# A change to a kernel

A Trainium2 kernel in Tile for eight cores. Each change is traced through the code before it is run; then its result is given, and at the end why.

## The inputs

From the reference program:

~~~python
D_MODEL = 1024
BATCH = 1
SEQ = 512
DEPTH = 2
GRID_W = 64
MEM_LEN = 256
HEAD_DIM = 64
NA_HEADS = 6
NA_WIDTH = NA_HEADS * HEAD_DIM
HY_WIDTH = 256
DIL_HEADS = 6
DIL_WIDTH = DIL_HEADS * HEAD_DIM
MIX_WIDTH = NA_WIDTH + HY_WIDTH + DIL_WIDTH
IN_COLS = 3 * MIX_WIDTH
NA_ROWS = 8
NA_COLS = 16
HY_SHORT = 3
HY_BANDS = 16
HY_EMB = 2 * HY_BANDS + 1
HY_FILTER_W = 64
HY_SHORT_DECAY_PCT = 0.3
HY_LONG_DECAY_PCT = 1.5
HY_TARGET = 1e-2
DIL_CONFIGS = ((128, 1), (512, 4), (2048, 16))
T5_BUCKETS = 32
T5_MAX_DIST = 1024
XA_HEADS = 4
XA_HEAD_DIM = D_MODEL // XA_HEADS
FFN_HIDDEN = 2816
RMS_EPS = 1e-6
NEG_INF = -1e30
FFN1_PRE, FFN1_POST, MIX_PRE, MIX_GROUP, MIX_POST, XA_PRE, XA_MEM, XA_POST, FFN2_PRE, FFN2_POST = range(10)
N_NORMS = 10
kernel_name = "hybrid_natten_hyena_dilated_encoder"
~~~

The reference program's inputs, by name, type and shape, before any split over the cores:

~~~text
x: bfloat16 [1, 512, 1024]
mem: bfloat16 [1, 256, 1024]
norm_g: bfloat16 [2, 10, 1024]
w_in: bfloat16 [2, 1024, 3072]
w_out: bfloat16 [2, 1024, 1024]
na_rpb: bfloat16 [2, 6, 15, 31]
t5_table: bfloat16 [32, 6]
hy_conv_w: bfloat16 [2, 3, 768]
hy_conv_b: bfloat16 [2, 768]
hy_f_w1: bfloat16 [2, 33, 64]
hy_f_b1: bfloat16 [2, 64]
hy_f_w2: bfloat16 [2, 64, 64]
hy_f_b2: bfloat16 [2, 64]
hy_f_w3: bfloat16 [2, 64, 64]
hy_f_b3: bfloat16 [2, 64]
hy_f_w4: bfloat16 [2, 64, 512]
hy_freq: bfloat16 [2, 64]
hy_decay: bfloat16 [2, 512]
hy_skip: bfloat16 [2, 256]
xa_wq: bfloat16 [2, 1024, 1024]
xa_wkv: bfloat16 [2, 1024, 2048]
xa_wo: bfloat16 [2, 1024, 1024]
ffn_w_in: bfloat16 [2, 2, 1024, 5632]
ffn_w_out: bfloat16 [2, 2, 2816, 1024]
~~~

## The kernel

This version passes the check below. Parts that the changes do not touch are left out, as marked.

~~~python
import math
import ml_dtypes
import numpy as np
import concourse.bass as bass
from concourse import mybir
F32 = mybir.dt.float32
BF = mybir.dt.bfloat16
AF = mybir.ActivationFunctionType
ALU = mybir.AluOpType
AX = mybir.AxisListType
GROUPS = [list(range(8))]
ALL = ("core_a", "core_b", "hbm")
NEG = -1e30
EPS = 1e-6
L = 512
# ... lines 16 to 28 left out
def _constants():
# ... lines 30 to 39 left out
    C, S = np.cos(ang), np.sin(ang)
# ... lines 41 to 43 left out
    tl = np.linspace(0.0, 1.0, L, dtype=np.float32)[:, None]
# ... lines 45 to 69 left out
def kernel(tc, ins, outs):
    nc = tc.nc
    out = outs[0]
    pid = nc.partition_id()
    cst = {k: nc.inline_tensor(v, name="c_" + k) for k, v in _constants().items()}
    ENG = mybir.EngineType
    with (
# ... lines 77 to 79 left out
        tc.psum_pool(name="ps", bufs=1) as pp,
    ):
# ... lines 82 to 85 left out
        def mm(name="mm"):
            return pp.tile([128, 512], F32, name=name, tag="mm", bufs=5)
        def sm(name="sm"):
            return pp.tile([128, 512], F32, name=name, tag="sm", bufs=1)
        def tpt(shape, dt=BF):
            return pp.tile(shape, dt, name="tp", tag="tp", bufs=2)
        xb = [cp.tile([128, 256], BF, name="xb%d" % a) for a in range(2)]
        def load_x(a):
            xsrc = ins["x"][0]
            ld(xb[a][:], bass.AP(tensor=xsrc.tensor, offset=xsrc.offset + a * 32 * 1024, ap=[[256, 4], [1024, 32], [1, 256]]))
        ng = ins["norm_g"]
        gv = {}
        def load_g(l, *ns):
            for n in ns:
                t = sp.tile([128, 256], BF, name="gv", tag="gv", bufs=8)
                src = ng[l, n:n + 1, :]
                ld(t[:], bass.AP(tensor=src.tensor, offset=src.offset, ap=[[256, 4], [0, 32], [1, 256]]))
                gv[l, n] = t
        load_x(0)
        pair = cp.tile([128, 128], F32, name="pair")
        ld(pair[:], cst["pair"][:, :])
        load_g(0, 0)
        load_x(1)
        idfl = cp.tile([128, 256], BF, name="idfl")
        ld(idfl[:], cst["idfl"][:, :])
        ident, flip = idfl[:, 0:128], idfl[:, 128:256]
        def load_wi(l, i, gate=False):
# ... lines 113 to 116 left out
            for part in range(2):
                for gu in range(2):
                    for h in range(2):
                        k0 = h * 4 + part * 2
                        ld(wi[:, k0:k0 + 2, gu * 352:(gu + 1) * 352],
                           wsrc[:, k0:k0 + 2, bass.ds(pid * 352 + gu * 2816, 352)])
            return wi
        def load_wo(l, i):
            wo = wp.tile([128, 3, 1024], BF, name="wo", tag="wo", bufs=2)
            src = ins["ffn_w_out"][l, i]
            for m, R in enumerate((128, 128, 96)):
                for c in range(2):
                    ld(wo[0:R, m, c * 512:(c + 1) * 512], src[m * 128:m * 128 + R, c * 512:(c + 1) * 512])
# ... lines 130 to 132 left out
        def load_mix(l):
            wm = wp.tile([128, 8, 480], BF, name="wm", tag="wm", bufs=1)
            src = ins["w_in"][l].rearrange("(kt p) c -> p kt c", p=128)
            offa = pid * 64 + ((pid + 2) // 8) * 1536
            offb = (pid // 2) * 64 + 2048
            for base, dst in ((384, 128), (0, 0)):
                ld(wm[:, :, dst:dst + 64], src[:, :, bass.ds(offa + base, 64)])
                ld(wm[:, :, dst + 64:dst + 128], src[:, :, bass.ds(offb + base, 64)])
            for w in range(3):
                ld(wm[:, :, 256 + w * 32:288 + w * 32], src[:, :, bass.ds(pid * 32 + 1152 + w * 256, 32)])
            ld(wm[:, :, 352:416], src[:, :, bass.ds(offa + 768, 64)])
            ld(wm[:, :, 416:480], src[:, :, bass.ds(offb + 768, 64)])
            return wm
        def load_sq(late, name, src):
            w = late.tile([128, 8, 1024], BF, name=name, tag=name, bufs=1)
            s = src.rearrange("(kt p) c -> p kt c", p=128)
# ... lines 149 to 153 left out
        def send(o, i, **kw):
            s = CC["sems"].pop(0)
            inc = CC["cc"].remote_dma_broadcast_einops(o, i, remote_sem=s, **kw)
            CC["cc"].wait_inc(s, inc, acquire=[o])
        def collective(outs_, n):
            CC["ctx"] = tc.collective(replica_groups=GROUPS, shared_outs=outs_, sems=n)
            CC["cc"] = CC["ctx"].__enter__()
            CC["sems"] = list(CC["cc"].sems)
        def end_collective():
# ... lines 163 to 174 stand in the diff
            st = pp.tile([128, 1], F32, name="st", tag="sm", bufs=1)
            nc.tensor.matmul(st[:], lhsT=pair[:], rhs=ss[:], start=True, stop=True)
            if fine == 2:
                yield 0.4, 0.22
            e = sp.tile([128, 1], F32, name="e")
            nc.vector.tensor_scalar(out=e[:], in0=st[:], scalar1=EPS, scalar2=None, op0=ALU.add)
# ... lines 181 to 194 stand in the diff
                yield
            yield from rpow(ss, rb := [], fine)
            r = rb[0]
            if fine:
                yield 0.9, 0
            d = X[a] if dst is None else dst
            nc.vector.scalar_tensor_tensor(out=d[:], in0=fg[:], scalar=r[:], in1=res[a][:], op0=ALU.mult, op1=ALU.add)
            res[a] = X[a]
        def pre_steps(a, l, n, box, fine=1):
            ss = sp.tile([128, 1], F32, name="ss")
            junk = sp.tile([128, 256], BF, name="junk")
            nc.vector.scalar_tensor_tensor(out=junk[:], in0=res[a][:], scalar=1.0 / 1024, in1=res[a][:], op0=ALU.mult, op1=ALU.mult, accum_out=ss[:])
            if fine == 2:
                yield 0.98, 0
            xg = sp.tile([128, 256], F32, name="xg", tag="fg", bufs=2)
            nc.vector.tensor_tensor(out=xg[:], in0=res[a][:], in1=gv[l, n][:], op=ALU.mult)
            if fine < 2:
                yield
            yield from rpow(ss, rb := [], fine)
            r = rb[0]
            if fine:
                yield 0.9, 0
            u = sp.tile([128, 256], BF, name="u", tag="u", bufs=2)
            nc.vector.tensor_scalar(out=u[:], in0=xg[:], scalar1=r[:], scalar2=None, op0=ALU.mult)
            yield 0.42, 0
            box.append(transpose2(u, nc.vector.tensor_copy))
        def transpose2(u, copy):
            tp = tpt([128, 2, 128])
            for j in range(2):
                nc.tensor.transpose(tp[:, j, :], u[:, j * 128:(j + 1) * 128], ident)
            uT = sp.tile([128, 2, 128], BF, name="uT", tag="uT", bufs=3)
            copy(out=uT[:], in_=tp[:])
            return uT
        def pre_gather(a, l, n, ev, fine=0):
            box = []
            yield from pre_steps(a, l, n, box, fine)
            send(ev[a][:], box[0][:].rearrange("p a b -> p (a b)"), repeat="R p f -> S p R f")
        def evt(e, j, q):
            return e[:, :, j * 128 + q * 32:j * 128 + q * 32 + 32]
        def run(gen):
            for _ in gen or ():
                pass
        def merge(bulk, chain, at):
            for n, _ in enumerate(bulk):
                for _ in range(at.count(n)):
# ... lines 240 to 243 left out
        def both_steps(g0, g1, lag=0, rest_later=False):
            gens = [g0, g1]
            live = [True, True]
            for _ in range(lag):
                live[0] = live[0] and next(g0, "end") != "end"
                yield
            while live[0]:
                for k in range(2):
                    if live[k]:
                        live[k] = next(gens[k], "end") != "end"
                        yield
            if not rest_later:
                yield from g1
# ... lines 257 to 263 stand in the diff
                    if cost is None:
                        return
                t0 = max(t[k], free) if cost[1] else t[k]
                free = t0 + cost[1] if cost[1] else free
                t[k] = t0 + cost[0]
                mark[k] = cost[2] if len(cost) > 2 else None
        ROWS = (128, 128, 96)
        def ffn_bulk(a, ev, wts, recv, hooks={}):
            def hook(k):
                for f in hooks.get((a, k), ()):
                    f()
            wi, wo = wts
            hT = sp.tile([128, 3, 2, 8, 16], BF, name="hT", tag="hT", bufs=2)
            for m in range(3):
                R = ROWS[m]
                acc = mm("acc")
                for gu in range(2):
                    c0 = gu * 352 + m * 128
                    n = 0
                    for j in range(2):
                        for q in range(4):
                            nc.tensor.matmul(acc[0:R, gu * 256:gu * 256 + 256], lhsT=wi[:, q * 2 + j, c0:c0 + R],
                                             rhs=evt(ev[a], j, q), start=(n == 0), stop=(n == 7))
                            n += 1
                    yield
                    if gu == 1:
                        th = sp.tile([128, 256], F32, name="th")
                        nc.scalar.activation(out=th[0:R, :], in_=acc[0:R, 0:256], func=AF.Tanh, scale=0.5)
                        aa = sp.tile([128, 256], F32, name="a")
                        nc.vector.scalar_tensor_tensor(out=aa[0:R, :], in0=th[0:R, :], scalar=1.0, in1=acc[0:R, 0:256], op0=ALU.add, op1=ALU.mult)
                        nc.vector.tensor_tensor(
                            out=hT[0:R, m].rearrange("p t s i -> p s t i"),
                            in0=aa[0:R, :].rearrange("p (s t i) -> p s t i", s=8, t=2),
                            in1=acc[0:R, 256:512].rearrange("p (s t i) -> p s t i", s=8, t=2), op=ALU.mult)
                    hook("g%d" % (m * 2 + gu))
                    if gu == 1:
                        yield
            part = sp.tile([128, 8, 256], BF, name="part%d" % a, tag="part%d" % a, bufs=1)
            pv = part[:].rearrange("p (q t) d -> p q t d", t=2)
            os = []
            def out_mm(n, ms):
                dh, tt = n // 2, n % 2
                for m in ms:
                    R = ROWS[m]
                    nc.tensor.matmul(os[n][:], lhsT=hT[0:R, m, tt].rearrange("p s i -> p (s i)"),
                                     rhs=wo[0:R, m, dh * 512:(dh + 1) * 512], start=(m == 0), stop=(m == 2))
            for n in range(3):
                os.append(mm("o"))
                out_mm(n, (0, 1))
            yield
            for n in range(4):
                dh, tt = n // 2, n % 2
                if n == 3:
                    os.append(mm("o"))
                out_mm(n, (2,) if n < 3 else (0, 1, 2))
                dst = pv[:, 2 * dh:2 * dh + 2, tt, :]
                ov = os[n][:].rearrange("p (q d) -> p q d", q=2)
                if tt == 0:
                    nc.scalar.copy(out=dst, in_=ov)
                else:
                    nc.vector.tensor_copy(out=dst, in_=ov)
                hook("o%d" % n)
                if tt == 1:
                    send(recv[a][dh * 64:(dh + 1) * 64], part[:, 4 * dh:4 * dh + 4, :], rearrange="R (S i) m d -> S (m i) R d")
                yield
            hook("end")
        def ffn_sum(a, l, npost, recv, dst=None):
            f = mm("f")
            for r8 in range(8):
                nc.tensor.matmul(f[:, 0:256], lhsT=ident, rhs=recv[a][:, r8, :], start=(r8 == 0), stop=(r8 == 7))
            yield from post_steps(f, a, l, npost, 0.5, 0.25, dst, fine=1)
        def ffn_chain(a, l, npost, recv, nl, npre, ev):
            yield from ffn_sum(a, l, npost, recv)
            yield from pre_gather(a, nl, npre, ev, fine=1)
        WA, WB = [], []
        msk = cp.tile([128, 64], BF, name="msk")
        P = {}
        def bias_loads(pr):
# ... lines 342 to 351 left out
            T = [nc.dram_tensor("bias_tab%d" % l, [12, 15, 128], BF) for l in range(2)]
# ... lines 353 to 361 left out
        def bias_read():
            T = P["T"]
            for l in range(2):
                wa = cp.tile([128, 14, 64], BF, name="WA%d" % l)
                hd = T[l][bass.ds(pid, 1)]
# ... lines 367 to 370 left out
            hd = T[0][bass.ds(pid // 2 + 8, 1)]
# ... lines 372 to 415 left out
        def hy_loads2(pr):
# ... lines 417 to 436 left out
            for w in range(3):
                src = ins["hy_conv_w"][0, 0, bass.ds(pid * 32 + w * 256, 32)]
                ldp(cwb[w * 32:(w + 1) * 32].rearrange("p a b -> p (a b)").unsqueeze(2), bass.AP(tensor=src.tensor, offset=src.offset, ap=[[1, 32], [768, 6], [1, 1]]))
                src = ins["hy_conv_b"][0, bass.ds(pid * 32 + w * 256, 32)]
# ... lines 441 to 478 left out
        def hy_w4(pr):
            hd = pr.tile([128, 4, 2, 2, 32], F32, name="hyhd", tag="hyhd", bufs=1)
# ... lines 481 to 491 left out
        def hy_F():
            hs, sk = P["hs"], P["sk"]
            F = mm("Frs")
# ... lines 495 to 500 left out
            for l in range(2):
                fr = Fv[:, 0, :, l, :]
                fs = Fv[:, 1, :, l, :]
                for q in range(2):
                    nc.vector.scalar_tensor_tensor(out=G1[l][:, q], in0=fr, scalar=1.0 / 512, in1=sk[:, l, :].unsqueeze(1).broadcast_to([128, 4, 32]),
                                                   op0=ALU.mult, op1=ALU.add)
                    nc.scalar.mul(out=G2[l][:, q], in_=fs, mul=(-1.0 if q == 0 else 1.0) / 512)
        def mem_loads(pr):
            mb = pr.tile([128, 1024], BF, name="memb", bufs=1)
            src = ins["mem"][0]
            for c in range(2):
                ld(mb[:, c * 512:(c + 1) * 512], src[bass.ds((pid % 2) * 128, 128), c * 512:(c + 1) * 512])
# ... lines 513 to 518 left out
        def mem_norm(pr):
# ... lines 520 to 522 left out
            nc.scalar.activation(out=mn[:], in_=mb[:], func=AF.Square, scale=1.0 / 32, accum_out=ms[:])
            nc.vector.tensor_scalar(out=ms[:], in0=ms[:], scalar1=EPS, scalar2=None, op0=ALU.add)
            mr = pr.tile([128, 1], F32, name="memr", bufs=1)
            nc.gpsimd.tensor_tensor(out=mr[:], in0=ms[:], in1=mhalf[:, 0:1], op=ALU.pow)
            nc.vector.tensor_scalar(out=mn[:], in0=mb[:], scalar1=mr[:], scalar2=None, op0=ALU.mult)
            P["mn"] = mn
            P["mT"] = pr.tile([128, 8, 128], BF, name="memT", bufs=1)
        def mem_T(k):
            tp = pp.tile([128, 4, 128], BF, name="memtp", tag="tp", bufs=2)
            for kk in range(4):
                nc.tensor.transpose(tp[:, kk, :], P["mn"][:, (k + kk) * 128:(k + kk + 1) * 128], ident)
            nc.vector.tensor_copy(out=P["mT"][:, k:k + 4, :], in_=tp[:])
        mg1 = cp.tile([128, 8, 128], BF, name="memg1")
        def mem_g(pr, l):
            mg = pr.tile([128, 8, 128], BF, name="memg0", tag="memn", bufs=1) if l == 0 else mg1
            nc.gpsimd.tensor_tensor(out=mg[:], in0=P["mT"][:], in1=P["gm"][l][:].unsqueeze(2).broadcast_to([128, 8, 128]), op=ALU.mult)
            P["mg%d" % l] = mg
        def xa_tiles():
            k0 = wp.tile([128, 8, 704], BF, name="kt0", tag="wi", bufs=2)[:].rearrange("p a b -> p (a b)")
            k1 = wp.tile([128, 3, 1024], BF, name="kt1", tag="wo", bufs=2)[:].rearrange("p a b -> p (a b)")
            v = lambda t: t.rearrange("p (k c) -> p k c", k=8)
            return dict(wk=v(k0[:, 0:2048]), wv=v(k0[:, 2048:4096]), wq=v(k1[:, 0:2048]), qt=[v(k0[:, 4096:5120]), v(k1[:, 2048:3072])])
        def xa_loads(l, V):
            for nm, src, off in (("wq", ins["xa_wq"], 0), ("wk", ins["xa_wkv"], 0), ("wv", ins["xa_wkv"], 1024)):
                w = src[l].rearrange("(kt p) c -> p kt c", p=128)
                for k in range(0, 8, 2):
                    ld(V[nm][:, k:k + 2, :], w[:, k:k + 2, bass.ds((pid // 2) * 256 + off, 256)])
        def xa_wo_load(l, late, V):
            w = late.tile([128, 2, 1024], BF, name="wov", tag="wov", bufs=1)
            for c in range(2):
                for h in range(2):
                    ld(w[:, c, h * 512:(h + 1) * 512], ins["xa_wo"][l][bass.ds((pid // 2) * 256 + c * 128, 128), h * 512:(h + 1) * 512])
            V["wo"] = w
        def xa_q(V):
            for c in range(2):
                tp = pp.tile([128, 8, 128], BF, name="qtp", tag="tp", bufs=2)
                for k in range(8):
                    nc.tensor.transpose(tp[:, k, :], V["wq"][:, k, c * 128:(c + 1) * 128], ident)
                (nc.scalar.copy if c == 0 else nc.vector.tensor_copy)(out=V["qt"][c], in_=tp[:])
                yield
        def xa_k(l, V):
            o = mm("kps")
            for w in range(2):
                for c in range(2):
                    for k in range(8):
                        nc.tensor.matmul(o[:, (w * 2 + c) * 128:(w * 2 + c + 1) * 128], lhsT=V["wv" if w else "wk"][:, k, c * 128:(c + 1) * 128],
# ... lines 569 to 573 left out
            V.update(kT=kT, vT=vT)
        def xa_m(V):
            V["M"] = sp.tile([128, 8, 256], BF, name="xM", tag="part0", bufs=1)[:].rearrange("p a b -> p (a b)")[:, 0:1024]
            for h in range(2):
                o = mm("mps")
                for k in range(4):
                    for c in range(2):
                        nc.tensor.matmul(o[:, k * 128:(k + 1) * 128], lhsT=V["qt"][c][:, h * 4 + k, :], rhs=V["kT"][:, c, :], start=(c == 0), stop=(c == 1))
                (nc.scalar.copy if h == 0 else nc.vector.tensor_copy)(out=V["M"][:, h * 512:(h + 1) * 512], in_=o[:])
        def xa_v(V):
            V["V"] = sp.tile([128, 8, 256], BF, name="xV", tag="part1", bufs=1)[:].rearrange("p a b -> p (a b)")[:, 0:1024]
            for h in range(2):
                o = mm("vps")
# ... lines 587 to 594 stand in the diff
            for nm in ("kp", "qp", "vp", "hp"):
                t[nm] = mm(nm)
            return t
        def proj(a, ev, wm, T):
            for nm, c0, w in (("kp", 128, 128), ("qp", 0, 128), ("hp", 256, 96), ("vp", 352, 128)):
                n = 0
                dst = T[nm][0:w, :].rearrange("p (s a t) -> p s a t", s=8, a=2)[:, :, a, :]
                for j in range(2):
                    for q in range(4):
                        nc.tensor.matmul(dst, lhsT=wm[:, q * 2 + j, c0:c0 + w], rhs=evt(ev[a], j, q), start=(n == 0), stop=(n == 7))
                        n += 1
                yield
        def mix_core(l, T, hooks, yrA, yrB):
            def hook(k):
# ... lines 609 to 615 stand in the diff
            nc.gpsimd.memset(va[:, :, :, 64:65], 1.0)
            kT = sp.tile([128, 512], BF, name="kT", bufs=1)
            qT = sp.tile([128, 512], BF, name="qT", bufs=1)
            vT = sp.tile([128, 512], BF, name="vT", tag="vx", bufs=1)
            nc.scalar.copy(out=kT[:], in_=kp[:])
            nc.vector.tensor_scalar(out=qT[0:64, :], in0=qp[0:64, :], scalar1=-0.125, scalar2=None, op0=ALU.mult)
            nc.vector.tensor_scalar(out=qT[64:128, 0:256], in0=qp[64:128, bass.ds((pid % 2) * 256, 256)], scalar1=-0.125, scalar2=None, op0=ALU.mult)
            uc = sp.tile([128, 512], F32, name="uc", tag="uc", bufs=1)[0:96]
            H = {}
            def hy0():
                nc.vector.tensor_scalar(out=uc, in0=hp[0:96, :], scalar1=cw[:, l, 1:2], scalar2=cw[:, l, 3:4], op0=ALU.mult, op1=ALU.add)
                nc.vector.scalar_tensor_tensor(out=uc[:, 1:512], in0=hp[0:96, 0:511], scalar=cw[:, l, 0:1], in1=uc[:, 1:512], op0=ALU.mult, op1=ALU.add)
            def hy1():
                nc.vector.scalar_tensor_tensor(out=uc[:, 0:511], in0=hp[0:96, 1:512], scalar=cw[:, l, 2:3], in1=uc[:, 0:511], op0=ALU.mult, op1=ALU.add)
                z = sp.tile([64, 512], BF, name="z", bufs=1)
                nc.scalar.copy(out=z[32:64, :], in_=uc[64:96, :])
                nc.vector.tensor_tensor(out=z[0:32, :], in0=uc[32:64, :], in1=uc[0:32, :], op=ALU.mult)
                H["z"] = z
            def hy2():
                tz = pp.tile([128, 4, 64], BF, name="tz", tag="sm", bufs=1)
                for tt in range(4):
                    nc.tensor.transpose(tz[:, tt, :], H["z"][:, tt * 128:(tt + 1) * 128], ident[0:64, 0:64])
                zT = sp.tile([128, 4, 64], BF, name="zT", bufs=1)
                nc.vector.tensor_copy(out=zT[:], in_=tz[:])
                H["zT"] = zT
            def hy3():
                Z = pp.tile([128, 2, 4, 32], F32, name="Z", tag="sm", bufs=1)
                for q in range(2):
                    for ft in range(4):
                        for tt in range(4):
                            nc.tensor.matmul(Z[:, q, ft, :], lhsT=dft[:, q * 4 + tt, ft * 128:(ft + 1) * 128], rhs=H["zT"][:, tt, 0:32], start=(tt == 0), stop=(tt == 3))
                T1 = sp.tile([128, 2, 4, 32], F32, name="T1", tag="th")
                T2 = sp.tile([128, 2, 4, 32], F32, name="T2", tag="a")
                nc.vector.tensor_tensor(out=T1[:], in0=Z[:], in1=G1[l][:], op=ALU.mult)
                for q in range(2):
                    nc.vector.tensor_tensor(out=T2[:, q], in0=Z[:, 1 - q], in1=G2[l][:, q], op=ALU.mult)
                Y = sp.tile([128, 2, 4, 32], BF, name="Y", bufs=1)
                nc.vector.tensor_tensor(out=Y[:], in0=T1[:], in1=T2[:], op=ALU.add)
                H["Y"] = Y
            def hy4():
                yp = pp.tile([128, 4, 32], F32, name="yp", tag="sm", bufs=1)
# ... lines 657 to 666 stand in the diff
                b = hd * 64
                S = mm("S")
                Wt = BT["A", l] if hd == 0 else BT["B"]
                w0 = (384 - 128 * qi) if hd == 0 else 128 * (1 - qi)
                nc.tensor.matmul(S[:], lhsT=qT[b:b + 64, qi * 128:(qi + 1) * 128], rhs=kT[b:b + 64, :], start=True, stop=True)
                nm = sp.tile([128, 1], F32, name="nm", bufs=3)
                nc.vector.tensor_tensor_reduce(out=S[:], in0=S[:], in1=Wt[:].rearrange("p a b -> p (a b)")[:, w0:w0 + 512], scale=1.0, scalar=3e38,
                                               op0=ALU.add, op1=ALU.min, accum_out=nm[:])
                Pb = sp.tile([128, 512], BF, name="P", tag="P", bufs=3)
                nc.scalar.activation(out=Pb[:], in_=S[:], func=AF.Exp, bias=nm[:], scale=-1.0)
                U[un] = Pb
            def att_t(un):
                tp = tpt([128, 4, 128])
                for kt in range(4):
                    nc.tensor.transpose(tp[:, kt, :], U[un][:, kt * 128:(kt + 1) * 128], ident)
                PT = sp.tile([128, 4, 128], BF, name="PT", tag="PT", bufs=2)
                if un % 2 == 0:
                    nc.scalar.copy(out=PT[:], in_=tp[:])
                else:
                    nc.vector.tensor_copy(out=PT[:], in_=tp[:])
                U[un] = PT
            def att_v(un):
                hd = 0 if un < 4 else 1
                if un % 2 == 0:
                    U["ot"] = mm("ot")
                ov = U["ot"][0:64, 0:260].rearrange("p (s c) -> p s c", s=4)
                for s in range(2):
                    for kt in range(4):
                        nc.tensor.matmul(ov[:, (un % 2) * 2 + s, :], lhsT=U[un][:, kt, s * 64:(s + 1) * 64], rhs=va[:, kt, hd, :], start=(kt == 0), stop=(kt == 3))
                if un % 2 == 1:
# ... lines 697 to 703 stand in the diff
                tv = tpt([128, 4, 128])
                for kt in range(4):
                    nc.tensor.transpose(tv[:, kt, :], vT[:, kt * 128:(kt + 1) * 128], ident)
                nc.scalar.copy(out=va[:, :, :, 0:64], in_=tv[:].rearrange("p t (h c) -> p t h c", h=2))
            att_s(0)
            hy0()
            att_s(1)
            vprep()
            hy1()
            hook("u0")
# ... lines 714 to 717 left out
            hook("u1")
# ... lines 719 to 721 left out
            hook("u2")
# ... lines 723 to 725 left out
            att_s(4)
            hook("u3")
            att_t(3)
            att_v(2)
            att_s(5)
            att_t(4)
            att_v(3)
            att_t(5)
            att_v(4)
# ... lines 735 to 773 stand in the diff
                for q in range(4):
# ... lines 775 to 785 stand in the diff
            S = sq_mm(rows_lhs(box[0]), lambda k, q: Mx[:, 2 * q:2 * q + 2, k * 128:(k + 1) * 128])
            yield 1.85, 1.75
            nm = sp.tile([128, 1], F32, name="xnm")
            nc.vector.tensor_reduce(out=nm[:], in_=S[:, 0:256], axis=AX.X, op=ALU.max, negate=True)
            Pb = sp.tile([128, 256], BF, name="xP", tag="xr", bufs=2)
            den = sp.tile([128, 1], F32, name="xden")
            nc.scalar.activation(out=Pb[:], in_=S[:, 0:256], func=AF.Exp, bias=nm[:], accum_out=den[:])
            yield 0.95, 0
            rd = sp.tile([128, 1], F32, name="xrd")
            nc.vector.reciprocal(out=rd[:], in_=den[:])
            Pn = sp.tile([128, 256], BF, name="xPn", tag="xn", bufs=2)
            nc.vector.tensor_scalar(out=Pn[:], in0=Pb[:], scalar1=rd[:], scalar2=None, op0=ALU.mult)
            yield 0.38, 0
            PT = transpose2(Pn, nc.vector.tensor_copy)
            yield 0.6, 0.22, "f2"
            f = sq_mm(rows_lhs(PT), lambda k, q: Vx[:, k, q * 256:(q + 1) * 256])
            yield from post_steps(f, a, l, 7, 1.0, 1.0, fine=2)
            yield from pre_gather(a, l, 8, ev, fine=2)
        def load_gg(l):
            b = cp.tile([128, 8], BF, name="gg%d" % l)
# ... lines 806 to 821 left out
        W = {}
        gg = [load_gg(0), load_gg(1)]
        XV = [xa_tiles()]
        def loads_b():
            bias_write()
            W["wm"] = load_mix(0)
            bias_read()
            xa_loads(0, XV[0])
            dft_loads()
            load_g(0, 4, 5)
            W["f2"] = load_ffn(0, 1)
# ... lines 833 to 842 left out
        }
        late_ctx = tc.sbuf_pool(name="late", bufs=1, reuse_waits="tile")
        def open_late():
            prep_ctx.__exit__(None, None, None)
            W["late"] = late_ctx.__enter__()
            W["wout"] = load_sq(W["late"], "wout", ins["w_out"][0])
            xa_wo_load(0, W["late"], XV[0])
            load_g(0, 7, 8)
        M0 = {
# ... lines 852 to 859 stand in the diff
        def ffn_out(a):
            ob = sp.tile([128, 256], BF, name="ob", tag="u", bufs=2)
            yield from ffn_sum(a, 1, 9, recv, ob)
            send(evs[0][a][:], ob[:], repeat="R p f -> S p R f")
            dst = out[0].rearrange("(r a t) d -> a t r d", r=8, a=2)[a]
            for q in range(4):
                nc.sync.dma_start(out=dst[:, :, q * 256:(q + 1) * 256], in_=evs[0][a][q * 32:(q + 1) * 32])
        def proj_q(a, ev, wm, T, V):
            yield from proj(a, ev, wm, T)
            yield from xa_q(V)
        def mix_all(l, ev, hooks):
            nonlocal ms
            T = mix_tiles()
            heat(8 if l == 1 else 5)
            merge(proj_q(0, ev, W["wm"], T, XV[l]), CH[1], [0, 1, 2, 3])
            for f in hooks.get("pre", ()):
                f()
            if l == 1:
                W["f2"] = load_ffn(1, 1, gate=True)
                load_g(1, 4, 5, 7)
                xa_k(1, XV[1])
                bias_flip(1)
            run(proj(1, ev, W["wm"], T))
            ms.__exit__(None, None, None)
            def again():
# ... lines 885 to 898 stand in the diff
                nc.tensor.matmul(wt[:, 0:256], lhsT=xb[0][:, 0:128], rhs=xb[0][:], start=True, stop=True)
                yield
        def start():
            yield from both_steps(pre_gather(0, 0, 0, evs[0]), pre_gather(1, 0, 0, evs[0]), lag=1)
        wg = warm(30)
        for _ in range(3):
            next(wg)
        for _ in start():
            for _ in range(3):
                next(wg, None)
        run(wg)
        hy_loads2(pr)
        run(ffn_bulk(0, evs[0], (wi, wo), recv, F0))
        merge(ffn_bulk(1, evs[0], (wi, wo), recv, F0), ffn_chain(0, 0, 1, recv, 0, 2, evs[1]), FF)
        CH[1] = ffn_chain(1, 0, 1, recv, 0, 2, evs[1])
        def exp_table():
            t = sp.tile([128, 1], F32, name="et")
# ... lines 916 to 928 stand in the diff
            next(tl[1])
        merge(ffn_bulk(0, evs[0], W["f2"], recv), tl[1], [0, 1, 3, 4, 6, 7])
        XV.append(xa_tiles())
        merge(ffn_bulk(1, evs[0], W["f2"], recv), ffn_chain(0, 0, 9, recv, 1, 0, evs[1]), FF)
        xa_loads(1, XV[1])
        xa_wo_load(1, late, XV[1])
        heat(3)
# ... lines 936 to 946 stand in the diff
        merge(ffn_bulk(1, evs[1], W["f2"], recv), ffn_out(0), [3, 4, 6])
        heat(6)
        run(ffn_out(1))
        end_collective()
        ms.__exit__(None, None, None)
        late_ctx.__exit__(None, None, None)
~~~

## The check

Each version is built for the chip and then run in the instruction-level simulator with its race detector on. The run must end, and the outputs must be finite and agree with the reference within bounds. A version can fail by a data race, a semaphore race, a deadlock, NaN or inf, wrong values, a read of memory that it has not written, or a refusal by the build. The simulator fills memory that was never written with NaN and refuses most reads of bytes that still belong to an earlier tile. Tile gives a tile its slot at its first write; tiles of one tag take their slots in the order in which the code first writes them, while other ready work may be reordered; a deadlock over slots is found when the kernel is built. The race detector takes semaphore waits and drains, with what follows from them, as order. Queue order serves between TensorE's matmuls and transposes, except in the row-tile case below; on another engine it does not order a compute instruction's write after an earlier compute instruction's read, whatever the distance. It also counts as data races, when nothing orders them, two engines on one PSUM bank and 32-partition quadrant, reads included; two matmuls from different row tiles of one tiling mode into one bank and quadrant; and two Pool instructions in which different Q7 cores both read or both write the same 16 partitions, the cores being counted from each operand's start partition. A wait on an engine's compute instruction covers its earlier compute instructions. Most reads of SBUF or PSUM bytes last written under another tensor's name are refused, padding included.

## Change 1, to the kernel above

~~~diff
--- before.py
+++ after.py
@@ -163,12 +163,14 @@
             CC["ctx"].__exit__(None, None, None)
         evs = [[cp.tile([128, 8, 256], BF, name="ev%d%d" % (k, a)) for a in range(2)] for k in range(2)]
         recv = [cp.tile([128, 8, 256], BF, name="recv%d" % a) for a in range(2)]
-        yrA = cp.tile([64, 8, 96], BF, name="yrA")
+        yrA = cp.tile([64, 8, 64], BF, name="yrA")
+        yrH = cp.tile([64, 8, 32], BF, name="yrH")
         yrB = cp.tile([64, 8, 64], BF, name="yrB")
         Mx = cp.tile([128, 8, 1024], BF, name="Mx")
         Vx = cp.tile([128, 8, 1024], BF, name="Vx")
-        mhalf = cp.tile([128, 3], F32, name="mhalf")
+        mhalf = cp.tile([128, 4], F32, name="mhalf")
         nc.vector.memset(mhalf[:], -0.5)
+        mhalf4 = mhalf[:].rearrange("p (a b) -> p a b", a=2)
         X = [cp.tile([128, 256], F32, name="X%d" % a) for a in range(2)]
         res = [xb[0], xb[1]]
         def rpow(ss, box, fine):
@@ -181,14 +183,14 @@
             r = sp.tile([128, 1], F32, name="r")
             nc.gpsimd.tensor_tensor(out=r[:], in0=e[:], in1=mhalf[:, 0:1], op=ALU.pow)
             box.append(r)
-        def post_steps(f, a, l, n, fscale, gscale, dst=None, fine=1):
+        def post_steps(f, a, l, n, fscale, gscale, dst=None, fine=1, sums=True):
             ss = sp.tile([128, 1], F32, name="ss")
             junk = sp.tile([128, 256], BF, name="junk")
-            if fine == 2:
+            if fine == 2 and sums:
                 yield 1.9, 1.75
             nc.scalar.activation(out=junk[:], in_=f[:, 0:256], func=AF.Square, scale=fscale / 32.0, accum_out=ss[:])
             if fine == 2:
-                yield 0.45, 0
+                yield 0.45, 0, "st%d" % n
             fg = sp.tile([128, 256], F32, name="fg", tag="fg", bufs=2)
             nc.vector.scalar_tensor_tensor(out=fg[:], in0=f[:, 0:256], scalar=gscale, in1=gv[l, n][:], op0=ALU.mult, op1=ALU.mult)
             if fine < 2:
@@ -257,7 +259,7 @@
         def timed(g0, g1, lag):
             t, mark, free, done = [0.0, lag], [None, None], 0.0, set()
             while True:
-                k = int(t[1] < t[0] and (mark[1] is None or (mark[1] == "S" and "f2" in done)))
+                k = int(t[1] < t[0] and (mark[1] is None or (mark[1] == "S" and "st7" in done)))
                 cost = next((g0, g1)[k], None)
                 if k == 0:
                     done.add(mark[0])
@@ -587,8 +589,6 @@
                 for c in range(2):
                     nc.tensor.matmul(o[:], lhsT=V["vT"][:, c, :], rhs=V["wo"][:, c, h * 512:(h + 1) * 512], start=(c == 0), stop=(c == 1))
                 (nc.scalar.copy if h == 0 else nc.vector.tensor_copy)(out=V["V"][:, h * 512:(h + 1) * 512], in_=o[:])
-        def xa_send(V):
-            send(Mx[:], V["M"], repeat="R p f -> S p R f")
             send(Vx[:], V["V"], repeat="R p f -> S p R f")
         def mix_tiles():
             t = {}
@@ -609,7 +609,8 @@
                 for f in hooks.get(k, ()):
                     f()
             kp, qp, hp, vp = T["kp"], T["qp"], T["hp"], T["vp"]
-            ysA = sp.tile([64, 8, 96], BF, name="ysA", bufs=1)
+            ysA = sp.tile([64, 8, 64], BF, name="ysA", bufs=1)
+            ysH = sp.tile([64, 8, 32], BF, name="ysH", bufs=1)
             ysB = sp.tile([64, 8, 64], BF, name="ysB", bufs=1)
             nc.gpsimd.memset(ysB[:], 0.0)
             va = sp.tile([128, 4, 2, 65], BF, name="va", bufs=1)
@@ -657,10 +658,10 @@
                 for tt in range(4):
                     for n in range(8):
                         nc.tensor.matmul(yp[:, tt, :], lhsT=dft[:, 8 + n, tt * 128:(tt + 1) * 128], rhs=H["Y"][:, n // 4, n % 4, :], start=(n == 0), stop=(n == 7))
-                yv = ysA[:].rearrange("p (t h) c -> p t h c", h=2)
+                yv = ysH[:].rearrange("p (t h) c -> p t h c", h=2)
                 for h in range(2):
                     b = h * 64
-                    nc.vector.tensor_tensor(out=yv[:, :, h, 64:96], in0=yp[b:b + 64], in1=H["zT"][b:b + 64, :, 32:64], op=ALU.mult)
+                    nc.vector.tensor_tensor(out=yv[:, :, h, :], in0=yp[b:b + 64], in1=H["zT"][b:b + 64, :, 32:64], op=ALU.mult)
             U = {}
             def att_s(un):
                 hd, qi = (0, un) if un < 4 else (1, un - 4)
@@ -697,7 +698,7 @@
                     rc = sp.tile([64, 4], F32, name="rc")
                     nc.vector.reciprocal(out=rc[:], in_=ov[:, :, 64])
                     s0 = (un // 2) * 4
-                    dst = ysA[:, s0:s0 + 4, 0:64] if hd == 0 else ysB[:, bass.ds((pid % 2) * 4, 4), :]
+                    dst = ysA[:, s0:s0 + 4, :] if hd == 0 else ysB[:, bass.ds((pid % 2) * 4, 4), :]
                     nc.vector.tensor_tensor(out=dst, in0=ov[:, :, 0:64], in1=rc[:].unsqueeze(2).broadcast_to([64, 4, 64]), op=ALU.mult)
             def vprep():
                 nc.scalar.copy(out=vT[:], in_=vp[:])
@@ -735,39 +736,10 @@
             att_v(5)
             hook("pv")
             hook("manual")
+            send(yrH[:], ysH[:], rearrange="R p S f -> S p R f")
             send(yrA[:], ysA[:], rearrange="R p S f -> S p R f")
             send(yrB[:], ysB[:], rearrange="R p S f -> S p R f")
             hook("a2a")
-        def group_norm(yrA, yrB, gg, hook=None):
-            s4 = sp.tile([64, 4], F32, name="s4")
-            a384 = 1.0 / math.sqrt(384.0)
-            srcs = [(yrA[:, 0:6, 0:64], a384), (yrA[:, :, 64:96], 1.0 / 16), (yrA[:, 6:8, 0:64], a384), (yrB[:], a384)]
-            for q, (s, sc) in enumerate(srcs):
-                junk = sp.tile([128, 512], BF, name="junkg", bufs=1)[0:64].rearrange("p (a b) -> p a b", a=8)
-                jv = junk[:, 0:s.shape[1], 0:s.shape[2]]
-                if q in (0, 3):
-                    nc.scalar.activation(out=jv, in_=s, func=AF.Square, scale=sc, accum_out=s4[:, q:q + 1])
-                else:
-                    nc.vector.scalar_tensor_tensor(out=jv, in0=s, scalar=sc * sc, in1=s, op0=ALU.mult, op1=ALU.mult, accum_out=s4[:, q:q + 1])
-            nc.vector.tensor_tensor(out=s4[:, 2:3], in0=s4[:, 2:3], in1=s4[:, 3:4], op=ALU.add)
-            s3 = sp.tile([64, 3], F32, name="s3")
-            nc.vector.tensor_scalar(out=s3[:], in0=s4[:, 0:3], scalar1=EPS, scalar2=None, op0=ALU.add)
-            r3 = sp.tile([64, 3], F32, name="r3")
-            nc.gpsimd.tensor_tensor(out=r3[:], in0=s3[:], in1=mhalf[0:64, :], op=ALU.pow)
-            if hook:
-                hook()
-            yn = sp.tile([64, 16, 64], BF, name="yn", tag="uc", bufs=1)
-            nc.vector.tensor_scalar(out=yn[:, 0:6, :], in0=yrA[:, 0:6, 0:64], scalar1=r3[:, 0:1], scalar2=None, op0=ALU.mult)
-            nc.scalar.activation(out=yn[:, 6:10, :].rearrange("p a b -> p (a b)").rearrange("p (r c) -> p r c", r=8), in_=yrA[:, :, 64:96], func=AF.Copy, scale=r3[:, 1:2])
-            nc.vector.tensor_scalar(out=yn[:, 10:12, :], in0=yrA[:, 6:8, 0:64], scalar1=r3[:, 2:3], scalar2=None, op0=ALU.mult)
-            ysel = yrB[:].rearrange("p (j e) f -> p j e f", e=2)[:, :, bass.ds(pid // 4, 1), :]
-            nc.vector.tensor_scalar(out=yn[:, 12:16, :].unsqueeze(2), in0=ysel, scalar1=r3[:, 2:3], scalar2=None, op0=ALU.mult)
-            tp = tpt([128, 8, 64])
-            for k in range(8):
-                nc.tensor.transpose(tp[:, k, :], yn[:, 2 * k:2 * k + 2, :].rearrange("p a b -> p (a b)"), ident[0:64, 0:64])
-            yT = sp.tile([128, 8, 64], BF, name="yT", bufs=1)
-            nc.vector.tensor_tensor(out=yT[:], in0=tp[:], in1=gg[:].unsqueeze(2).broadcast_to([128, 8, 64]), op=ALU.mult)
-            return yT
         def sq_mm(lhs, rhs):
             f = mm("f")
             for k in range(8):
@@ -775,11 +747,81 @@
                     nc.tensor.matmul(f[q * 32:(q + 1) * 32, 0:256], lhsT=lhs(k), rhs=rhs(k, q), start=(k == 0), stop=(k == 7),
                                      tile_position=(0, q * 32))
             return f
+        def group_out(yrA, yrB, gg, wout, late_pe):
+            s4 = sp.tile([64, 4], F32, name="s4")
+            a384 = 1.0 / math.sqrt(384.0)
+            jk = sp.tile([128, 512], BF, name="junkg", bufs=1)[0:64]
+            nc.scalar.activation(out=jk[:, 0:384].rearrange("p (a b) -> p a b", a=6), in_=yrA[:, 0:6, :], func=AF.Square, scale=a384, accum_out=s4[:, 0:1])
+            for q, sv, sc in ((1, yrH[:], 1.0 / 256), (2, yrA[:, 6:8, :], 1.0 / 384)):
+                j = sp.tile([128, 256], BF, name="junk")[0:64, 0:sv.shape[1] * sv.shape[2]].rearrange("p (a b) -> p a b", a=sv.shape[1])
+                nc.vector.scalar_tensor_tensor(out=j, in0=sv, scalar=sc, in1=sv, op0=ALU.mult, op1=ALU.mult, accum_out=s4[:, q:q + 1])
+            yT = sp.tile([128, 8, 64], BF, name="yT", bufs=1)
+            tp = tpt([128, 6, 64])
+            for k in range(6):
+                j = k if k < 3 else 3
+                src = (yrH[:, 4 * (k - 3):4 * (k - 2), :] if k in (3, 4) else yrA[:, 2 * j:2 * j + 2, :]).rearrange("p a b -> p (a b)")
+                nc.tensor.transpose(tp[:, k, :], src, ident[0:64, 0:64])
+            nc.vector.tensor_tensor(out=yT[:, 0:6, :], in0=tp[:], in1=gg[:, 0:6].unsqueeze(2).broadcast_to([128, 6, 64]), op=ALU.mult)
+            st = pp.tile([128, 2, 2], F32, name="st", tag="sm", bufs=1)
+            for a in range(2):
+                b = a * 32
+                nc.tensor.matmul(st[:, a, :], lhsT=pair[b:b + 32, :], rhs=s4[b:b + 32, 0:2], start=True, stop=True)
+            e = sp.tile([128, 2, 2], F32, name="e01", bufs=1)
+            nc.vector.tensor_scalar(out=e[:], in0=st[:], scalar1=EPS, scalar2=None, op0=ALU.add)
+            r01 = sp.tile([128, 2, 2], F32, name="r01", bufs=1)
+            nc.gpsimd.tensor_tensor(out=r01[:], in0=e[:], in1=mhalf4, op=ALU.pow)
+            fa = [mm("fa") for _ in range(2)]
+            fd = mm("fd")
+            def part(o, a, k0, k1, first, last):
+                for k in range(k0, k1):
+                    for q in range(4):
+                        nc.tensor.matmul(o[q * 32:(q + 1) * 32], lhsT=yT[:, k, a * 32:(a + 1) * 32], rhs=wout[:, k, q * 256:(q + 1) * 256],
+                                         start=(k == first), stop=(k == last), tile_position=(0, q * 32))
+            Ft = sp.tile([128, 512], F32, name="F", tag="uc", bufs=1)
+            F = [Ft[:, a * 256:(a + 1) * 256] for a in range(2)]
+            def early(a):
+                part(fa[a][:, 0:256], a, 0, 3, 0, 2)
+                part(fa[a][:, 256:512], a, 3, 5, 3, 4)
+            def early_sum(a):
+                nc.scalar.activation(out=F[a], in_=fa[a][:, 0:256], func=AF.Copy, scale=r01[:, a, 0:1])
+                nc.vector.scalar_tensor_tensor(out=F[a], in0=fa[a][:, 256:512], scalar=r01[:, a, 1:2], in1=F[a], op0=ALU.mult, op1=ALU.add)
+            early(0)
+            yb = sp.tile([64, 4, 64], BF, name="yb", bufs=1)
+            ysel = yrB[:].rearrange("p (j e) f -> p j e f", e=2)[:, :, bass.ds(pid // 4, 1), :]
+            nc.vector.tensor_copy(out=yb[:].unsqueeze(2), in_=ysel)
+            nc.scalar.activation(out=jk[:, 0:256].rearrange("p (a b) -> p a b", a=4), in_=yb[:], func=AF.Square, scale=a384, accum_out=s4[:, 3:4])
+            tp2 = tpt([128, 2, 64])
+            for k in range(2):
+                nc.tensor.transpose(tp2[:, k, :], yb[:, 2 * k:2 * k + 2, :].rearrange("p a b -> p (a b)"), ident[0:64, 0:64])
+            nc.vector.tensor_tensor(out=yT[:, 6:8, :], in0=tp2[:], in1=gg[:, 6:8].unsqueeze(2).broadcast_to([128, 2, 64]), op=ALU.mult)
+            st2 = pp.tile([128, 2], F32, name="st", tag="sm", bufs=1)
+            for a in range(2):
+                b = a * 32
+                for q in (2, 3):
+                    nc.tensor.matmul(st2[:, a:a + 1], lhsT=pair[b:b + 32, :], rhs=s4[b:b + 32, q:q + 1], start=(q == 2), stop=(q == 3))
+            part(fd[:, 0:256], 0, 5, 8, 5, 7)
+            e2 = sp.tile([128, 2], F32, name="e2", bufs=1)
+            nc.vector.tensor_scalar(out=e2[:], in0=st2[:], scalar1=EPS, scalar2=None, op0=ALU.add)
+            r2 = sp.tile([128, 2], F32, name="r2", bufs=1)
+            nc.gpsimd.tensor_tensor(out=r2[:], in0=e2[:], in1=mhalf[:, 0:2], op=ALU.pow)
+            early_sum(0)
+            nc.vector.scalar_tensor_tensor(out=F[0], in0=fd[:, 0:256], scalar=r2[:, 0:1], in1=F[0], op0=ALU.mult, op1=ALU.add)
+            def second():
+                early(1)
+                part(fd[:, 256:512], 1, 5, 8, 5, 7)
+                yield 1.9, 1.75
+                early_sum(1)
+                nc.vector.scalar_tensor_tensor(out=F[1], in0=fd[:, 256:512], scalar=r2[:, 1:2], in1=F[1], op0=ALU.mult, op1=ALU.add)
+                yield 0.7, 0
+                late_pe()
+                yield 0, 0
+            return F, second()
         def rows_lhs(uT):
             return lambda k: uT[:, k % 2, (k // 2) * 32:(k // 2) * 32 + 32]
-        def tail(a, l, yT, wout, ev):
-            f = sq_mm(lambda k: yT[:, k, a * 32:(a + 1) * 32], lambda k, q: wout[:, k, q * 256:(q + 1) * 256])
-            yield from post_steps(f, a, l, 4, 1.0, 1.0, fine=2)
+        def tail(a, l, F, ev, first=()):
+            yield from first
+            f = F[a]
+            yield from post_steps(f, a, l, 4, 1.0, 1.0, fine=2, sums=False)
             box = []
             yield from pre_steps(a, l, 5, box, fine=2)
             yield 0.6, 0.22, "S"
@@ -852,8 +894,9 @@
             "u0": [lambda: hy_w4(pr), hy_F],
             "u2": [lambda: xa_k(0, XV[0])],
             "u3": [open_late],
-            "pv": [lambda: xa_m(XV[0]), lambda: xa_v(XV[0])],
-            "a2a": [lambda: xa_send(XV[0])],
+            "pv": [lambda: xa_m(XV[0])],
+            "a2a": [lambda: send(Mx[:], XV[0]["M"], repeat="R p f -> S p R f")],
+            "late": lambda: xa_v(XV[0]),
         }
         FF = [3, 4, 6, 7, 9, 10]
         FB = [0, 1, 3, 4, 6, 7]
@@ -885,14 +928,14 @@
                 nonlocal ms
                 ms = manual({ENG.Pool})
             mix_core(l, T, dict(hooks, manual=[again]), yrA, yrB)
-            return group_norm(yrA, yrB, gg[l])
+            return group_out(yrA, yrB, gg[l], W["wout"], hooks["late"])
         def heat(n):
             wt = mm("wt")
             for _ in range(2 * n):
                 nc.tensor.matmul(wt[:, 0:256], lhsT=xb[0][:, 0:128], rhs=xb[0][:], start=True, stop=True)
         CH = {}
-        shared = [t[:] for t in evs[0] + evs[1] + recv + [yrA, yrB, Mx, Vx]]
-        collective(shared, 38)
+        shared = [t[:] for t in evs[0] + evs[1] + recv + [yrA, yrH, yrB, Mx, Vx]]
+        collective(shared, 40)
         def warm(n):
             wt = mm("wt")
             for _ in range(n):
@@ -916,13 +959,13 @@
             nc.scalar.activation(out=t[:], in_=mhalf[:, 0:1], func=AF.Exp)
         M0["pre"] = [lambda: mem_T(0), lambda: mem_T(4), lambda: mem_g(pr, 0), lambda: mem_g(pr, 1),
                      lambda: hy_mlp_a(pr, 2), lambda: bias_flip(0), bias_flip_b, lambda: hy_mlp_b(pr), exp_table]
-        yT = mix_all(0, evs[1], M0)
+        F, second = mix_all(0, evs[1], M0)
         late = W["late"]
         W["wm"] = load_mix(1)
         load_g(0, 9)
         f10 = load_ffn(1, 0)
-        tl = [tail(a, 0, yT, W["wout"], evs[0]) for a in range(2)]
-        timed(tl[0], tl[1], 2.75)
+        tl = [tail(0, 0, F, evs[0]), tail(1, 0, F, evs[0], second)]
+        timed(tl[0], tl[1], 0.5)
         load_g(1, 0, 1, 2)
         W["wout"] = load_sq(late, "wout", ins["w_out"][1])
         for _ in range(4):
@@ -936,11 +979,11 @@
         merge(ffn_bulk(0, evs[1], f10, recv), ffn_chain(1, 0, 9, recv, 1, 0, evs[1]), FB)
         merge(ffn_bulk(1, evs[1], f10, recv), ffn_chain(0, 1, 1, recv, 1, 2, evs[0]), FF)
         CH[1] = ffn_chain(1, 1, 1, recv, 1, 2, evs[0])
-        M1 = {"pv": [lambda: xa_m(XV[1]), lambda: xa_v(XV[1])], "a2a": [lambda: xa_send(XV[1])]}
-        yT = mix_all(1, evs[0], M1)
+        M1 = {"pv": [lambda: xa_m(XV[1])], "a2a": [lambda: send(Mx[:], XV[1]["M"], repeat="R p f -> S p R f")], "late": lambda: xa_v(XV[1])}
+        F, second = mix_all(1, evs[0], M1)
         load_g(1, 8, 9)
-        tl = [tail(a, 1, yT, W["wout"], evs[1]) for a in range(2)]
-        timed(tl[0], tl[1], 2.75)
+        tl = [tail(0, 1, F, evs[1]), tail(1, 1, F, evs[1], second)]
+        timed(tl[0], tl[1], 0.5)
         for _ in range(4):
             next(tl[1])
         merge(ffn_bulk(0, evs[1], W["f2"], recv), tl[1], [0, 1, 3, 4, 6, 7])
~~~

### Trace

1. The hunks in order.
 - Buffers: `yrA` shrinks to [64,8,64], new `yrH` [64,8,32], `mhalf` grows to 4 columns, `mhalf4` views it as [128,2,2].
 - `post_steps`: new `sums` flag, and its second yield is now marked "st%d".
 - `timed`: the gate "f2" becomes "st7".
 - `xa_send` is removed. Its `Vx` send moves to the end of `xa_v`.
 - `mix_core`: new `ysH`; `hy4` writes it and att_v writes `ysA` at full width. There is an added send of `yrH`.
 - `group_norm` is replaced by `group_out`: `s4`, `junkg`, `junk`, `yT`, `tp`, `st`/`st2` (tag "sm", bufs=1), `fa`/`fd` (tag "mm", bufs=5), `Ft` (tag "uc"), `yb`.
 - `tail` takes `F` and a `first` generator. M0/M1 hooks change, and `timed` lag goes from 2.75 to 0.5.
 - `collective` takes 40 semaphores instead of 38 and `yrH` joins the shared outputs.

2. Semaphores of the collective. Each `send` pops one. Before, a layer sent yrA, yrB, Mx and Vx; now yrH, yrA, yrB, Mx and Vx. That is one more per layer over two layers, so 38 + 2 = 40. The count agrees and `pop(0)` does not run dry.

3. Who writes `ysH` before its send? `yv = ysH[:].rearrange("p (t h) c -> p t h c", h=2)` gives [64,4,2,32]. h=0 and h=1 each write [64,4,32] from `yp[b:b+64]`, so all eight slots are covered. `ysA` receives s0=0 (un=1) and s0=4 (un=3), all 64 columns. Both buffers are complete. On the receiving side `yrH` is covered by the einops send and by `wait_inc(..., acquire=[o])`.

4. Is `Vx` read before its send is traced? Second runs inside tail 1. `timed` starts with t=[0, 0.5]. Tail 0 first yields 0.45 with mark "st4", so it runs again and passes 0.5 with rpow's first 0.4. Then second's first step is taken and sets t[1] near 2.5, its next adds 0.7, and `late_pe()` runs when t[0] passes about 3.2. Tail 0 still has rpow's 0.9 and then pre_steps' 0.98, 0.4, 0.9 and 0.42 and the "S" yield before anything reads `Vx`, so it reaches that read beyond 5. The send is traced first, and the read depends on it.

5. Tag "mm", five slots. First writes in code order are fa[0] (early(0)), fd (first part), fa[1] (early(1)), then xa_v's two "vps". fa[0] is read by early_sum(0), traced before fa[1]. fd and fa[1] are released by reads that precede late_pe. No slot waits on a later writer of its own chain, so this gives no cycle. For "sm", `st2` is first written after `e` reads `st`: a wait, not a cycle.

6. Start flags within fa and fd. `part` uses `tile_position=(0, q * 32)` with K=128 lhsT and 32 output partitions, so the tiles are column tiles in separate quadrants. Group k=0..2 closes before k=3..4 opens in the other 256 columns. The second group's first matmul clears bits and not data, as the Trainium skill's PSUM page states, and the closed sum stays. fd[:,256:512] is likewise opened after fd[:,0:256] closed. Nothing is lost.

7. Statistics arithmetic and operands. s4[:,0] has scale a384 (squared 1/384), s4[:,1] has 1/256 on 8×32 columns, s4[:,2] has 1/384 and s4[:,3] has a384 again. `junk` views hold 256 and 128 elements. All four columns are written before their matmuls: 0:2 by ACT and DVE, 2 by DVE, 3 by ACT. The Pool `pow` reads `e`, `mhalf4` and `e2`, all SBUF, with shapes [128,2,2] and [128,2]. No PSUM operand reaches Pool.

8. The `st` matmuls.
`nc.tensor.matmul(st[:, a, :], lhsT=pair[b:b + 32, :], rhs=s4[b:b + 32, 0:2], start=True, stop=True)` with b = a·32.
 - a=0: operands on partitions 0..31, K=32, M=128, output st[:,0,:], 2 columns on all four quadrants of the "sm" bank.
 - a=1: operands on partitions 32..63, K=32, output st[:,1,:], the same bank and the same four quadrants.
The Trainium skill's TensorE page takes the row tile from where lhsT/rhs start in SBUF, so these are row tiles 0 and 32 of one mode (32 rows by 128 columns).

9. Does anything order these two? The second has the same inputs as the first (`pair`, `s4`), which the first has already waited for. It needs nothing that reads `st`: `e` comes after both. The columns are disjoint, so no data dependency between them exists either. Tile leaves two TensorE instructions to queue order, which serves except across row tiles. The skill's PSUM page says that different row tiles must not access one bank at the same time and that software must synchronise them, with a collision error or silently wrong sums at 1–2 columns. Here there are 2 columns. The check counts exactly this pair as a data race.

10. The old code had no such pair: rpow's `st` uses `pair[:]` whole, K=128, a single row tile. The att_s matmuls on 64-row halves each take their own "mm" tile. The new `st2` repeats the fault: for a=0, q=2 and 3 use row tile 0, and for a=1, q=2 and 3 use row tile 32, all into one bank on all quadrants. Within one a, the accumulating pair shares a row tile and queue order serves.

11. Other places, briefly. `Ft` reuses "uc" as [128,512] F32, the shape of the old uc tile, which is last read in hy1 and so is released. `ysel` with `bass.ds(pid // 4, 1)` is the removed code's expression, now copied to `yb` with `unsqueeze(2)`, shapes [64,4,1,64] on both sides. Mark "st7" is set in tail 0's post_steps with n=7 and added to `done` at the following call. The transposes of `yrH` and `yrA` read 64 partitions at base 0 through `ident[0:64, 0:64]`, in one row tile.

12. Weighing. The semaphore count, slots, shapes and write order close. The pair of `st` matmuls from row tiles 0 and 32 into one bank and the same quadrants is adjacent, is unordered by any wait, and is met in layer 0 on every schedule. `st2` follows with the same fault. The forecast is a data race reported on the `st` bank, before any comparison of values.

Verdict before the run: it fails with a data race (chance of passing: 5 in 100).

### Result

The version failed with a data race.

~~~text
concourse.bass_interp.WorkerRaceCondition: Worker process crashed during simulation: 1 (exit code 1), 2 (exit code 1), 4 (exit code 1), 5 (exit code 1), 6 (exit code 1)
Worker 1 raised bass_rust.PsumBankConflict: PSUM bank conflict (core 0): PE WRITE(st_1261) and the earlier PE WRITE(st_1261) both use PSUM bank 5, partitions 0-31, and nothing orders them: the earlier instruction is PE instruction #1050 and engine PE is only synchronized with PE instructions through #1037. PSUM collision: two Tensor Engine matmuls from different row tiles (stationary operands at SBUF partitions 0 and 32, tiling mode 32x128) write the same PSUM bank quadrant (partitions 0-127 and 0-127) without ordering. The PE array runs different row tiles of one tiling mode concurrently; on  [cut]
Prior Instruction I-1262 :  PE Matmult wait:S[Activation_88]>=46 out=[dt.float32@st_1261_set:[[4, 128], [1, 2]]] in=[dt.float32@s4_1245_set:[[4, 32], [1, 2]], dt.float32@pair_116_set:[[128, 32], [1, 128]]] start_tensor_calc=True stop_tensor_calc=True tile_size=(32, 128) tile_position=(0, 0)  layer=timed_kernel
Current Instruction I-1263 :  PE Matmult out=[dt.float32@st_1261_set+2:[[4, 128], [1, 2]]] in=[dt.float32@s4_1245_set+128:[[4, 32], [1, 2]], dt.float32@pair_116_set+4096:[[128, 32], [1, 128]]] start_tensor_calc=True stop_tensor_calc=True tile_size=(32, 128) tile_position=(32, 0)  update:S[PE_88]+=2 layer=timed_kernel
Prior Instruction Traceback:
File "kernel.py", line 962, in kernel
F, second = mix_all(0, evs[1], M0)
File "kernel.py", line 931, in mix_all
return group_out(yrA, yrB, gg[l], W["wout"], hooks["late"])
File "kernel.py", line 768, in group_out
nc.tensor.matmul(st[:, a, :], lhsT=pair[b:b + 32, :], rhs=s4[b:b + 32, 0:2], start=True, stop=True)
Current Instruction Traceback
~~~

## Trying a fix

Step 9 found this fault. `I-1262` and `I-1263` are the two `st` matmuls, with operands at partitions 0 and 32 and outputs in bank 5, unordered because PE is synchronized only through #1037, before #1050. Step 10 names `st2`; both need a read and a slot release between row tiles.

~~~diff
--- before.py
+++ after.py
@@ -763,10 +763,10 @@
                 nc.tensor.transpose(tp[:, k, :], src, ident[0:64, 0:64])
             nc.vector.tensor_tensor(out=yT[:, 0:6, :], in0=tp[:], in1=gg[:, 0:6].unsqueeze(2).broadcast_to([128, 6, 64]), op=ALU.mult)
-            st = pp.tile([128, 2, 2], F32, name="st", tag="sm", bufs=1)
+            e = sp.tile([128, 2, 2], F32, name="e01", bufs=1)
             for a in range(2):
                 b = a * 32
-                nc.tensor.matmul(st[:, a, :], lhsT=pair[b:b + 32, :], rhs=s4[b:b + 32, 0:2], start=True, stop=True)
-            e = sp.tile([128, 2, 2], F32, name="e01", bufs=1)
-            nc.vector.tensor_scalar(out=e[:], in0=st[:], scalar1=EPS, scalar2=None, op0=ALU.add)
+                st = pp.tile([128, 2], F32, name="st", tag="sm", bufs=1)
+                nc.tensor.matmul(st[:], lhsT=pair[b:b + 32, :], rhs=s4[b:b + 32, 0:2], start=True, stop=True)
+                nc.vector.tensor_scalar(out=e[:, a, :], in0=st[:], scalar1=EPS, scalar2=None, op0=ALU.add)
             r01 = sp.tile([128, 2, 2], F32, name="r01", bufs=1)
             nc.gpsimd.tensor_tensor(out=r01[:], in0=e[:], in1=mhalf4, op=ALU.pow)
@@ -795,12 +795,12 @@
                 nc.tensor.transpose(tp2[:, k, :], yb[:, 2 * k:2 * k + 2, :].rearrange("p a b -> p (a b)"), ident[0:64, 0:64])
             nc.vector.tensor_tensor(out=yT[:, 6:8, :], in0=tp2[:], in1=gg[:, 6:8].unsqueeze(2).broadcast_to([128, 2, 64]), op=ALU.mult)
-            st2 = pp.tile([128, 2], F32, name="st", tag="sm", bufs=1)
+            e2 = sp.tile([128, 2], F32, name="e2", bufs=1)
             for a in range(2):
                 b = a * 32
+                st2 = pp.tile([128, 1], F32, name="st", tag="sm", bufs=1)
                 for q in (2, 3):
-                    nc.tensor.matmul(st2[:, a:a + 1], lhsT=pair[b:b + 32, :], rhs=s4[b:b + 32, q:q + 1], start=(q == 2), stop=(q == 3))
+                    nc.tensor.matmul(st2[:], lhsT=pair[b:b + 32, :], rhs=s4[b:b + 32, q:q + 1], start=(q == 2), stop=(q == 3))
+                nc.vector.tensor_scalar(out=e2[:, a:a + 1], in0=st2[:], scalar1=EPS, scalar2=None, op0=ALU.add)
             part(fd[:, 0:256], 0, 5, 8, 5, 7)
-            e2 = sp.tile([128, 2], F32, name="e2", bufs=1)
-            nc.vector.tensor_scalar(out=e2[:], in0=st2[:], scalar1=EPS, scalar2=None, op0=ALU.add)
             r2 = sp.tile([128, 2], F32, name="r2", bufs=1)
             nc.gpsimd.tensor_tensor(out=r2[:], in0=e2[:], in1=mhalf[:, 0:2], op=ALU.pow)
~~~

Each row tile now writes its own tile of tag "sm" with one slot, so the matmul at partition 32 waits for the Vector read of the earlier tile, which waited for its matmul. Sums and columns of `e` and `e2` stay the same, and no slot, semaphore or kilobyte is added. Each read follows its write directly, so no cycle arises. The risk is a later fault that the first hid, for instance in the order of the two tails. Chance of passing: 80 in 100.

The patched version passed the check.

The run confirms the cause and the whole patch under this check; it was not run on a chip. The patch cures the fault: a Vector read and a slot release now stand between the row tiles. It gives up any overlap of the two halves' matmuls. The sentence before the patch, "both need a read and a slot release", is too strong, since a different bank for each row tile would also do. The `st2` hunk is not proven alone.

## Why change 1 failed

The deciding rule is on the Trainium skill's PSUM page: different row tiles of one mode may not access one bank at the same time, and software has to order them. Before the change `group_norm` formed its sums with no matmul, and the matmul in `rpow` takes the whole of `pair`, so `st` had no second row tile.

On a chip the sums may be wrong: the skill page measured such pairs as silently wrong sums at 1-2 fp32 columns per matmul, and here there are 2 (`st`) or 1 (`st2`). This kernel on a chip: not run.

The trace in hindsight. The forecast was right. Steps 8 and 9 decided it, and both hold.

Step 4 is loose in one place: the yields it lists as still ahead of tail 0 count from t[0] = 0.85. When `late_pe()` runs, t[0] is about 4.03, and only the 0.42 and the "S" yield of that list remain. Its conclusion, that the send of `Vx` is traced before the read, holds.

The patched version also removes the second place, named in step 10. Its pass bears out the conclusions of steps 2, 4 and 5 for the check: semaphores, `Vx` order and slots.

To carry over. When a change splits a TensorE contraction into partition slices that lie in different row tiles of one tiling mode, such as those starting at 0 and 32, check that the slices' outputs do not share a PSUM bank and quadrant unless a wait or an explicit drain orders them; disjoint columns are not enough.
